# A change to a kernel

A Trainium2 kernel in Tile. Each change is traced through the code before it is run; then its result is given, and at the end why.

## The inputs

From the reference program:

~~~python
D_MODEL = 1024
BATCH = 1
SEQ = 256
DEPTH = 2
GRID_W = 64
CTX_LEN = 256
N_MIXERS = 2
N_A = (DEPTH + 1) // 2
N_B = DEPTH // 2
N_MOD = 9
D_FF = 2816
CONV_DIM = D_MODEL
CONV_W = 3
MLA_HEADS = 8
QK_NOPE = 128
QK_ROPE = 64
QK_HEAD = QK_NOPE + QK_ROPE
V_HEAD = 128
Q_LORA = 256
KV_LORA = 128
ROPE_BASE = 10000.0
QK_SCALE = QK_HEAD ** -0.5
Q_BLOCK = 128
EPS = 1e-6
kernel_name = "hybrid_shortconv_mla_macaron_dit"
_drawn_inputs = setup_inputs
def setup_inputs(seed: int = 0) -> dict:
    key = jax.random.key(seed)
    ks = jax.random.split(key, 24)
    f32 = jnp.float32
    def nrm(k, shape, scale):
        return jax.random.normal(k, shape, f32) * scale
    def gain(k, shape):
        return 1.0 + 0.1 * jax.random.normal(k, shape, f32)
    D = D_MODEL
    return {
        "x": nrm(ks[0], (BATCH, SEQ, D), 1.0),
        "c": nrm(ks[1], (BATCH, D), 1.0),
        "ctx": nrm(ks[2], (BATCH, CTX_LEN, D), 1.0),
        "c_ctx": nrm(ks[3], (D,), 1.0),
        "w_mod": nrm(ks[4], (DEPTH, D, N_MOD * D), 0.5 * D ** -0.5),
        "b_mod": nrm(ks[5], (DEPTH, N_MOD * D), 0.02),
        "g_norm": gain(ks[6], (DEPTH, 3, D)),
        "ffn_w1": nrm(ks[7], (DEPTH, 2, D, D_FF), D ** -0.5),
        "ffn_w3": nrm(ks[8], (DEPTH, 2, D, D_FF), D ** -0.5),
        "ffn_w2": nrm(ks[9], (DEPTH, 2, D_FF, D), D_FF ** -0.5),
        "sc_w_in": nrm(ks[10], (N_A, D, 3 * CONV_DIM), D ** -0.5),
        "sc_conv": nrm(ks[11], (N_A, CONV_W, CONV_DIM), CONV_W ** -0.5),
        "sc_w_out": nrm(ks[12], (N_A, CONV_DIM, D), CONV_DIM ** -0.5),
        "mla_w_a": nrm(ks[13], (N_B, D, Q_LORA + KV_LORA + QK_ROPE), D ** -0.5),
        "mla_g_qa": gain(ks[14], (N_B, Q_LORA)),
        "mla_w_uq": nrm(ks[15], (N_B, Q_LORA, MLA_HEADS * QK_HEAD), Q_LORA ** -0.5),
        "mla_g_kva": gain(ks[16], (N_B, KV_LORA)),
        "mla_w_ukv": nrm(ks[17], (N_B, KV_LORA, MLA_HEADS * (QK_NOPE + V_HEAD)), KV_LORA ** -0.5),
        "mla_g_q": gain(ks[18], (N_B, QK_HEAD)),
        "mla_g_k": gain(ks[19], (N_B, QK_HEAD)),
        "mla_w_o": nrm(ks[20], (N_B, MLA_HEADS * V_HEAD, D), (MLA_HEADS * V_HEAD) ** -0.5),
    }
def setup_inputs(seed=0):
    import zlib
    import numpy as np
    out = dict(_drawn_inputs(seed))
    spreads = {}
    factors = {'ctx': 3.897, 'mla_g_qa': 8.0, 'mla_g_kva': 8.0, 'mla_g_q': 8.0, 'mla_g_k': 8.0}
    for name, (base, spread) in spreads.items():
        noise = np.random.default_rng([zlib.crc32(name.encode()), seed]).standard_normal(out[name].shape)
        drawn = base * np.exp(spread * noise) if base else spread * noise
        out[name] = __import__('jax').numpy.asarray(drawn.astype(out[name].dtype))
    for name, factor in factors.items():
        out[name] = (out[name] * factor).astype(out[name].dtype)
    return out
~~~

## The kernel

This version passes the check below. Parts that the changes do not touch are left out, as marked.

~~~python
from contextlib import ExitStack, contextmanager
import numpy as np
import concourse.bass as bass
import concourse.tile as tile
from concourse import mybir
from concourse._compat import with_exitstack
F32 = mybir.dt.float32
F32R = mybir.dt.float32r
AF = mybir.ActivationFunctionType
ALU = mybir.AluOpType
AX = mybir.AxisListType
P = 128
D = 1024
ND = D // P
NLAT = 256
NCTX = 256
T = NLAT + NCTX
# ... lines 18 to 22 left out
GMAX = 8
HEADS = 8
QK_NOPE = 128
QK_ROPE = 64
QK_HEAD = QK_NOPE + QK_ROPE
V_HEAD = 128
Q_LORA = 256
KV_LORA = 128
QK_SCALE = QK_HEAD ** -0.5
KR_N = KV_LORA + QK_ROPE
FIRST_ORDER = """
g0 R0 h00 R1 r0 x0 g1 f0 l00 Y0 h01 l01 U0 A00 r1 x1 Y1 A0x f1 n1 a1 y1 h10 h11 l10 l11 U1 A10 h20 h21 l20 l21 U2 A20
n2 g2 r2 A01 x2 f2 a2 A11 n3 y2 a3 A21 y3 A02
g3 r3 A12 x3 f3 n4 a4 y4 h02 h03 l02 l03 A22 A03 A13 A23 n5 a5 y5 h12 h13 l12 l13 h22 h23 l22 l23 A04
g4 r4 A14 n6 x4 f4 a6 n7 y6 A24 A05 a7 y7 A15 A25 q Z A06 A07 A16 A17 A26 A27
"""
FIRST_MOD = ((0, 1), (1, 1), (2, 2), (4, 2), (6, 2))
MLA_ORDER = """L0 S Q01 Q00 Q02 L1 D0 D1 N0 T1 Q12 T0 D2 D3 Q10 D4 D5 Q11 D6 D7 R L2 L3 N1 X1 O0 U K00 T2 T3 V0 V1 X3 K10 O1 V2 V3 H K11 K01"""
FILL = (5, 14, 1, 6, 0)
EPS = 1e-6
GRID_W = 64
ROPE_BASE = 10000.0
LAT = (0, NLAT)
CTX = (NLAT, T)
# ... lines 47 to 52 left out
V_GQN = V_GKVA + 1
V_GKN = V_GQN + 1
V_GQR = V_GKN + 1
V_GKR = V_GQR + 64
V_N = V_GKR + 64
# ... lines 58 to 64 stand in the diff
WCOLS = 16 * P
NZ = NLAT + 2
ZCUT = 3
class Kern:
    def __init__(self, ctx, tc, a, out):
# ... lines 70 to 72 left out
        self.big = pool("big")
        self.wp = pool("wp", NB)
        self.rawp = pool("rawp", RAWB)
        self.tmp = pool("tmp", 2)
        self.psum = pool("psum", 8, space=bass.MemoryType.PSUM)
        self.n = 0
    def nm(self, s):
        self.n += 1
        return f"{s}_{self.n}"
    @contextmanager
    def in_order(self):
        traced = self.nc.cur_bb.bb.instructions
        last = traced[-1]
        yield
        traced = self.nc.cur_bb.bb.instructions
        at = next(k for k in reversed(range(len(traced))) if traced[k] is last) + 1
# ... lines 89 to 96 left out
    def mmps(self):
        return self.psum.tile([P, T], F32, tag="mm", name=self.nm("mm"))
    def plan(self):
        a = self.a
        u = []
        def ffn(l, s):
            for i, (f0, f1) in enumerate(PARTS):
                for f in range(f0, f1):
                    u.append((a["w13"][l, s, f], 16 * P))
                for d in range(ND // 2):
                    u.append((a[f"w2_{i}"][l, s, d], 2 * (f1 - f0) * P))
        ffn(0, 0)
        for ch in range(ND):
            u.append((a["cin_cu"][ch], 16 * P))
            u.append((a["cin_b"][ch], 8 * P))
        for i in range(ND // 2):
            u.append((a["cout"][i], 16 * P))
        ffn(0, 1)
        ffn(1, 0)
        u.append((a["waq"], ND * Q_LORA))
        u.append((a["wak"], ND * KR_N))
        for i in range(2):
            u.append((a["wuq"][i], HEADS * QK_HEAD))
        u.append((a["wukv"], 16 * P))
        for i in range(ND // 2):
            u.append((a["wo"][i], 16 * P))
# ... lines 123 to 129 left out
    def dma_to(self, j):
        while self.dma_pos < min(j, len(self.units)):
            ap, n = self.units[self.dma_pos]
            t = self.rawp.tile([P, WCOLS], F32, tag="raw", name=self.nm("raw"))
# ... lines 134 to 136 left out
    def wslot(self):
        return [self.wp.tile([P, WCOLS], F32R, tag=t, name=self.nm(t)) for t in ("wh", "wl")]
# ... lines 139 to 151 left out
    def conv_raw(self, j, raw, n, h, l, step):
        for b0 in range(0, n, step):
            b1 = min(b0 + step, n)
            self.nc.scalar.copy(h[:, b0:b1], raw[:, b0:b1])
            self.nc.vector.tensor_tensor(
                l[:, b0:b1], raw[:, b0:b1], h[:, b0:b1].bitcast(F32), ALU.subtract
# ... lines 158 to 160 left out
    def take(self):
        i = self.pos
        self.pos += 1
        return (i,) + self.ready.pop(i)
    def done(self, u, fine=False):
# ... lines 166 to 175 stand in the diff
    def group(self, ps, c, u, b0, x, ks):
        for n, k in enumerate(ks):
            self.mm3(ps, c, u, b0 + k, x, k, n == 0, n == len(ks) - 1)
    def split(self, src, h, l, scale=None):
        if scale is None:
            self.nc.scalar.copy(h, src)
            self.nc.vector.tensor_tensor(l, src, h.bitcast(F32), ALU.subtract)
        else:
            self.nc.scalar.activation(h, src, AF.Copy, scale=scale)
            self.nc.vector.scalar_tensor_tensor(l, src, scale, h.bitcast(F32), ALU.mult, ALU.subtract)
    def mod_setup(self):
# ... lines 187 to 191 left out
        for l in range(DEPTH):
            for js in ((0, 1), (2,), (3, 4), (5,), (6, 7), (8,)):
                for c in range(ND):
                    for j in js:
                        self.mod_order.append((l, j, c))
        self.mod_pos = NROW
        self.mod_dma = 0
        self.mod_tiles = {}
        self.credit = 0.0
# ... lines 201 to 210 stand in the diff
            self.mod_tiles[i] = t
            self.mod_dma += 1
    def mod_step(self):
        if self.mod_pos >= len(self.mod_order):
            return
# ... lines 216 to 221 left out
        self.mod_dma_to(i + 1)
        w = self.mod_tiles.pop(i)
        for cond in range(2):
            o = self.mod[:, l, m, cond:cond + 1]
            junk = self.gp.tile([P, D], F32, tag="junk", name=self.nm("junk"), bufs=1)
            ins = nc.vector.tensor_tensor_reduce(
                junk, w, self.crow[:, cond, :], 1.0, 0.0, ALU.mult, ALU.add, o
            )
            self.tc.keep_in_program_order(ins)
        if not self.hold:
            self.mod_dma_to(i + 1 + MODB)
        src, dst = self.mod[:, l, m, :], self.fin[:, l, m, :]
        if j in (1, 4, 7):
            g = V_GN + (l * 3 + j // 3) * ND + c
            nc.vector.tensor_scalar(dst, src, b, 1.0, ALU.add, ALU.add)
            nc.vector.tensor_scalar(dst, dst, self.vec[:, g:g + 1], None, ALU.mult)
        elif j in (2, 8):
            nc.vector.tensor_scalar(dst, src, b, 0.5, ALU.add, ALU.mult)
        else:
            nc.vector.tensor_scalar(dst, src, b, None, ALU.add)
# ... lines 242 to 252 left out
    def mod_copy(self, g):
        row = self.gp.tile([P, P], F32, tag="row", name=self.nm("row"), bufs=1)
        m = 2 * CP * FIRST_MOD[g][1]
        self.nc.scalar.copy(row[0:m, :], self.mrow[g][0:m, 0:P])
# ... lines 257 to 277 left out
    def f(self, l, j, c, cond):
        return self.fin[:, l, j * ND + c, cond:cond + 1]
# ... lines 280 to 286 left out
    def rsqrt(self, ss, n, w, out):
        nc = self.nc
        y = self.tmp.tile([P, T], F32, tag="t0", name=self.nm("ry"))
        m = self.tmp.tile([P, T], F32, tag="t1", name=self.nm("rm"))
        nc.scalar.activation(y[:, :w], ss, AF.Ln, bias=self.eps, scale=1.0 / n)
        nc.scalar.activation(y[:, :w], y[:, :w], AF.Exp, scale=-0.5)
        nc.vector.tensor_scalar(m[:, :w], ss, -0.5 / n, -0.5 * EPS, ALU.mult, ALU.add)
        q = self.tmp.tile([P, T], F32, tag="t2", name=self.nm("rq"), bufs=1)
        nc.vector.tensor_tensor(q[:, :w], y[:, :w], y[:, :w], ALU.mult)
        nc.vector.tensor_tensor(q[:, :w], q[:, :w], m[:, :w], ALU.mult)
        nc.vector.scalar_tensor_tensor(out, q[:, :w], 1.5, y[:, :w], ALU.add, ALU.mult)
    def square_acc(self, d, c):
        nc = self.nc
        sq = self.tmp.tile([P, T], F32, tag="sq", name=self.nm("sq"))
        nc.scalar.activation(sq[:, c[0]:c[1]], self.h[:, d, c[0]:c[1]], AF.Square)
        if d == ND - 1:
            return sq
        if d == 0:
            nc.gpsimd.tensor_copy(self.acc[:, c[0]:c[1]], sq[:, c[0]:c[1]])
        else:
            nc.gpsimd.tensor_tensor(
                self.acc[:, c[0]:c[1]], self.acc[:, c[0]:c[1]], sq[:, c[0]:c[1]], ALU.add
            )
        return sq
    def norm_stats(self, c, sq):
        nc = self.nc
        ss = self.mmps()
        o = ss[:, c[0]:c[1]]
        nc.tensor.matmul(o, self.ones, self.acc[:, c[0]:c[1]], start=True, stop=False)
        nc.tensor.matmul(o, self.ones, sq[:, c[0]:c[1]], start=False, stop=True)
        return ss
    def norm_apply(self, ss, c, l, j0, cond):
        w = c[1] - c[0]
        r = self.tmp.tile([P, T], F32, tag="rstd", name=self.nm("rstd"))
        self.rsqrt(ss[:, c[0]:c[1]], D, w, r[:, :w])
# ... lines 322 to 324 left out
    def norm_chunk(self, r, c, l, j0, cond, k, t=None):
        nc = self.nc
        w = c[1] - c[0]
        if t is None:
            t = self.tmp.tile([P, T], F32, tag="t0", name=self.nm("nt"))[:, :w]
            nc.vector.tensor_tensor(t, self.h[:, k, c[0]:c[1]], r, ALU.mult)
        u = self.tmp.tile([P, T], F32, tag="t1", name=self.nm("nu"))[:, :w]
        sh, a = self.f(l, j0, k, cond), self.f(l, j0 + 1, k, cond)
        yh, yl = self.yh[:, k, c[0]:c[1]], self.yl[:, k, c[0]:c[1]]
        nc.scalar.activation(yh, t, AF.Identity, bias=sh, scale=a)
# ... lines 335 to 347 stand in the diff
            if lo < hi:
                hh = self.h[:, d, lo:hi]
                self.nc.vector.scalar_tensor_tensor(
                    hh, ps[:, lo:hi], self.f(l, j, d, cond), hh, ALU.mult, ALU.add
                )
    def out_pair(self, u, x, ks, l, j, nxt, ctx_on):
        nk = len(ks)
        ds = (ND - 2, ND - 1)
        for e, d in enumerate(ds):
            ps = self.mmps()
            self.group(ps, LAT, u, e * nk, x, ks)
            self.residual(ps, d, LAT, l, j)
            sq = self.square_acc(d, LAT)
        self.new_y()
        cps = [self.mmps(), self.mmps()] if ctx_on else []
        steps = [(e, n) for e in range(len(cps)) for n in range(nk)]
        cut = 3 * nk // 4
        for e, n in steps[:cut]:
            self.mm3(cps[e], CTX, u, e * nk + ks[n], x, ks[n], n == 0, n == nk - 1)
        ss = self.norm_stats(LAT, sq)
        for e, n in steps[cut:]:
            self.mm3(cps[e], CTX, u, e * nk + ks[n], x, ks[n], n == 0, n == nk - 1)
        self.tc.keep_in_program_order(
            self.nc.scalar.preload_act_table_set("natural_log_exp_and_others"))
        self.norm_apply(ss, LAT, nxt[0], nxt[1], 0)
        self.pending = None
        if ctx_on:
            for e, d in enumerate(ds):
                self.residual(cps[e], d, CTX, l, j)
                sq2 = self.square_acc(d, CTX)
            self.pending = lambda: self.norm_apply(self.norm_stats(CTX, sq2), CTX, nxt[0], nxt[1], 1)
    def in_first(self, lat, ctx):
        for k in range(ND):
            for f in lat:
                f(k)
            if k == 1 and self.pending is not None:
                self.pending()
                self.pending = None
        for k in range(ND):
            for f in ctx:
                f(k)
    def by_k(self, c, ps, u, b0):
        return lambda k: self.mm3(ps, c, u, b0 + k, self.y, k, k == 0, k == ND - 1)
    def ffn_epi(self, p1, p3, g, f, w):
        nc = self.nc
        gh, gl = g
        s = self.tmp.tile([P, T], F32, tag="t3", name=self.nm("s"))
        nc.scalar.activation(s[:, :w], p1[:, :w], AF.Silu)
        nc.vector.tensor_tensor(s[:, :w], p3[:, :w], s[:, :w], ALU.mult)
        self.split(s[:, :w], gh[:, f, :w], gl[:, f, :w])
    def first_early(self, un, pss, g, l, j0):
        nc = self.nc
        def mms(ks):
            for k in ks:
                for u, pp in zip(un, pss):
                    for p, b in zip(pp, (0, ND)):
                        self.mm3(p, (0, NZ), u, b + k, self.z, k, k == 0, k == ND - 1)
        mms(range(ZCUT))
        ss = self.norm_stats(LAT, self.z_sq)
# ... lines 407 to 410 left out
        r = self.norm_apply(ss, LAT, l, j0, 0)
        for f, (p1, p3) in enumerate(pss):
            b = self.tmp.tile([P, 2], F32, tag="zb", name=self.nm("zb"))
            s = self.tmp.tile([P, T], F32, tag="t3", name=self.nm("zs"))[:, :NLAT]
            t = self.tmp.tile([P, T], F32, tag="sq", name=self.nm("zt"))[:, :NLAT]
            for i, p in enumerate((p1, p3)):
                nc.vector.tensor_copy(b[:, i:i + 1], p[:, NLAT:NLAT + 1])
            nc.vector.tensor_tensor(s, p1[:, :NLAT], r, ALU.mult)
            nc.scalar.activation(s, s, AF.Silu, bias=b[:, 0:1])
            nc.vector.tensor_tensor(t, p3[:, :NLAT], r, ALU.mult)
            nc.vector.scalar_tensor_tensor(s, t, b[:, 1:2], s, ALU.add, ALU.mult)
            self.split(s, g[0][:, f, :NLAT], g[1][:, f, :NLAT])
    def ffn(self, l, s, ctx_on, nxt, start=None, late=False):
        c = ALL if ctx_on else LAT
        w = c[1]
        us = w * 3 * ND / 2.37e3
        jg = 2 if s == 0 else 8
        for part, (f0, f1) in enumerate(PARTS):
            g = self.new_g()
            nf = f1 - f0
            first = 0
            if part == 0:
                first = 3 if start is not None else 2
                un, pss = [], []
                def more(n):
                    for _ in range(n):
                        un.append(self.take())
                        pss.append((self.mmps(), self.mmps()))
                if start is None:
# ... lines 440 to 443 left out
                if nxt is None:
                    self.first_early(un, pss, g, l, 6)
                elif start is not None:
                    start(un, pss, more)
                else:
                    self.in_first(mk(LAT), mk(CTX) if ctx_on else [])
                for f, (u, (p1, p3)) in enumerate(zip(un, pss)):
                    if nxt is not None:
                        self.ffn_epi(p1, p3, g, f, w)
                    self.done(u)
            for f in range(first, nf):
                u = self.take()
                p1, p3 = self.mmps(), self.mmps()
                self.group(p1, c, u, 0, self.y, range(ND))
                self.group(p3, c, u, ND, self.y, range(ND))
                self.ffn_epi(p1, p3, g, f, w)
                self.done(u)
                self.bg(2 * us)
            self.mod_need(l, (jg,))
            end = part == len(PARTS) - 1
            ks = list(range(nf))
            held = []
            for i in range(ND // 2):
                u = self.take()
                if end and i == 0 and nxt is not None:
                    self.mod_need(*nxt[2])
                if end and late and i >= ND // 2 - 2:
                    for e in range(2):
                        ps = self.mmps()
                        self.group(ps, LAT, u, e * nf, g, ks)
                        self.residual(ps, 2 * i + e, LAT, l, jg)
                        sq = self.square_acc(2 * i + e, LAT)
                    held.append(u)
                    self.late = held, g, ks, jg, sq
                    continue
                if end and i == ND // 2 - 1 and nxt is not None:
                    self.out_pair(u, g, ks, l, jg, nxt, ctx_on)
                    self.done(u, True)
                    continue
                for e in range(2):
                    d = 2 * i + e
                    ps = self.mmps()
                    self.group(ps, c, u, e * nf, g, ks)
                    self.residual(ps, d, c, l, jg)
                    if end:
                        if nxt is not None:
                            self.square_acc(d, c)
                        else:
                            self.nc.sync.dma_start(self.out[d], self.h[:, d, :NLAT])
                near = end and nxt is not None and i > 0
                self.done(u, near)
                self.bg(2 * us * nf / ND, near)
    def conv_epi(self, pc, pu, pb, z, ch):
        nc = self.nc
        cs = self.tmp.tile([P, T], F32, tag="t3", name=self.nm("cs"))
        cu = self.tmp.tile([P, T], F32, tag="t0", name=self.nm("cu"))
        o = self.tmp.tile([P, T], F32, tag="t1", name=self.nm("co"))
        nc.scalar.copy(cs, pc)
# ... lines 502 to 506 left out
        n = NLAT
        nc.vector.scalar_tensor_tensor(
            o3[:, :, 1:n], c3[:, :, 0:n - 1], w(0), o3[:, :, 1:n], ALU.mult, ALU.add
        )
        nc.vector.scalar_tensor_tensor(
            o3[:, :, 0:n - 1], c3[:, :, 1:n], w(2), o3[:, :, 0:n - 1], ALU.mult, ALU.add
        )
        nc.vector.tensor_tensor(o, pb, o, ALU.mult)
        self.split(o, z[0][:, ch, :], z[1][:, ch, :])
    def conv(self, l, nxt):
        z = self.new_g()
        for ch in range(ND):
            if ch != 1:
                ucu, ps = self.take(), [self.mmps() for _ in range(2)]
            else:
                ucu, ps = nxt_cu
            ub = self.take()
            ps.append(self.mmps())
            wb = ((ucu, 0), (ucu, ND), (ub, 0))
            if ch == 0:
                self.in_first([self.by_k(LAT, p, *w) for p, w in zip(ps, wb)], [])
                nxt_cu = self.take(), [self.mmps() for _ in range(2)]
                for p, b in zip(nxt_cu[1], (0, ND)):
                    self.group(p, LAT, nxt_cu[0], b, self.y, range(ND))
                self.in_first([], [self.by_k(CTX, p, *w) for p, w in zip(ps, wb)])
            else:
                for p, (u, b) in zip(ps, wb):
                    c = CTX if ch == 1 and u is ucu else ALL
                    self.group(p, c, u, b, self.y, range(ND))
            self.conv_epi(*ps, z, ch)
# ... lines 537 to 541 left out
        for i in range(ND // 2):
# ... lines 543 to 547 left out
            else:
                for e in range(2):
                    d = 2 * i + e
                    ps = self.mmps()
                    self.group(ps, ALL, u, e * ND, z, range(ND))
                    self.residual(ps, d, ALL, l, 5)
# ... lines 554 to 556 left out
    def rot(self, src, tt, tabs, out, nh):
        nc = self.nc
        n = nh * QK_ROPE
        z = self.tmp.tile([P, T], F32, tag="t3", name=self.nm("rz"))[:, :n]
        hv = lambda x: x.rearrange("p (h r) -> p h r", h=nh)
        tb = lambda t: t[:, tt:tt + 1, :].broadcast_to([P, nh, QK_ROPE])
# ... lines 563 to 565 left out
        for e in range(2):
            o = v4(out)[:, :, e, :]
            nc.gpsimd.tensor_tensor(o, o, v4(z)[:, :, 1 - e, :], ALU.add)
    def tiny_rsqrt(self, ss, n, cols, mp, keep=None):
        nc = self.nc
        ts = [mp.tile([P, 16], F32, tag=f"r{i}", name=self.nm("r"), bufs=4)[:, :cols] for i in range(3 if keep else 4)]
        if keep:
            ts.append(mp.tile([P, cols], F32, tag=keep, name=keep))
        y, m, q, o = ts
        nc.scalar.activation(y, ss, AF.Ln, bias=self.eps, scale=1.0 / n)
        nc.scalar.activation(y, y, AF.Exp, scale=-0.5)
        nc.vector.tensor_scalar(m, ss, -0.5 / n, -0.5 * EPS, ALU.mult, ALU.add)
        nc.vector.tensor_tensor(q, y, y, ALU.mult)
        nc.vector.tensor_tensor(q, q, m, ALU.mult)
        nc.vector.scalar_tensor_tensor(o, q, 1.5, y, ALU.add, ALU.mult)
        return o
    def sumsq(self, src, nh, w, out, scale=1.0):
        nc = self.nc
        for i in range(nh):
            j = self.tmp.tile([P, T], F32, tag="t2", name=self.nm("sj"), bufs=1)
# ... lines 586 to 588 left out
    def headsq(self, src, nh, out):
        nc = self.nc
        j = self.tmp.tile([P, T], F32, tag="sq", name=self.nm("hq"))
        nc.scalar.activation(j, src, AF.Square)
        nc.vector.tensor_reduce(out, j.rearrange("p (h r) -> p h r", h=nh), AX.X, ALU.add)
    def heads_acc(self, src, nh, out):
        j = self.tmp.tile([P, T], F32, tag="sq", name=self.nm("hq"))
        w = T // nh
        for i in range(nh):
            s = slice(i * w, (i + 1) * w)
            self.nc.scalar.activation(j[:, s], src[:, s], AF.Square, accum_out=out[:, i:i + 1])
    def mla(self, l, nxt, mp):
        nc = self.nc
# ... lines 602 to 609 stand in the diff
        b = nq + nq // 2
        cqT = [t[:, b:b + 2 * NLAT].rearrange("p (k t) -> p k t", k=2) for t in (arh, arl)]
        ckT = [t[:, b + 2 * NLAT:b + 2 * NLAT + T] for t in (arh, arl)]
        kn = mp.tile([P, 4, HEADS * P], F32, tag="kn", name="kn")
        krr = self.cst[:, P:].rearrange("p (t r) -> p t r", t=4)
        sskr = mp.tile([P, 4], F32, tag="sskr", name="sskr")
        gqk = mp.tile([P, 1], F32, tag="gqk", name="gqk")
        gq = self.vec[:, V_GQR:V_GQR + QK_ROPE]
        gk = self.vec[:, V_GKR:V_GKR + QK_ROPE]
        held, g, ks, jg, sq = self.late
        nk = len(ks)
        d0 = ND - 2 * len(held)
        cps = {}
        def out_step(d, n):
            if n == 0:
                cps[d] = self.mmps()
            self.mm3(cps[d], CTX, held[(d - d0) // 2], (d % 2) * nk + ks[n], g, ks[n], n == 0, n == nk - 1)
        def ctx_split(d):
            c = slice(*CTX)
            self.split(self.h[:, d, c], self.yh[:, d, c], self.yl[:, d, c], self.f(l, 4, d, 1))
        def out_end(d):
            self.residual(cps[d], d, CTX, l, jg)
            ctx_split(d)
            return self.square_acc(d, CTX)
        kv = []
        self.new_y()
        shc = [mp.tile([P, ND], F32R, tag=f"shc{i}", name=f"shc{i}") for i in range(2)]
        self.split(self.fin[:, l, 3 * ND:4 * ND, 1], *shc)
        for d in range(d0):
            ctx_split(d)
        steps = [(d, n) for d in range(d0, ND) for n in range(nk)]
        def fill(n):
            for _ in range(min(n, len(steps))):
                d, i = steps.pop(0)
                out_step(d, i)
                if i == nk - 1:
                    sqs[d] = out_end(d)
                    if d % 2:
                        self.done(held[(d - d0) // 2], d == d0 + 1)
# ... lines 649 to 652 left out
        ss = self.norm_stats(LAT, sq)
        fill(FILL[1])
        self.norm_apply(ss, LAT, l, 3, 0)
        ua = self.take()
        pc = [self.mmps() for _ in range(2)]
        def down(u, tt, c0, w, k):
            _, wh, wl = u
            ws = slice(k * w, (k + 1) * w)
            ts = slice(tt * P, (tt + 1) * P)
            o = (pa[tt] if c0 else pc[tt])[:, c0:c0 + w]
            mm(o, self.yh[:, k, ts], wh[:, ws], start=k == 0, stop=False)
            mm(o, self.yh[:, k, ts], wl[:, ws], start=False, stop=False)
            mm(o, self.yl[:, k, ts], wh[:, ws], start=False, stop=k == ND - 1)
        for k in range(ND):
            for tt in range(2):
                down(ua, tt, 0, Q_LORA, k)
            fill(FILL[2])
# ... lines 670 to 676 stand in the diff
        ct = {}
        ctok = self.tmp.tile([P, T], F32, tag="rstd", name=self.nm("ctok")).rearrange("p (t n) -> p t n", t=2)
        def part(tt, c0, w):
            if c0 and tt >= 2:
                return ctok[:, tt - 2, c0 - Q_LORA:c0 - Q_LORA + w]
            return (pa[tt] if c0 else pc[tt])[:, c0:c0 + w]
        def chain(tt, c0, w, n):
# ... lines 684 to 686 left out
            r = self.tiny_rsqrt(st, 1, 1, mp)
            t = self.tmp.tile([P, T], F32, tag="t0", name=self.nm("ta"))
            nc.vector.tensor_scalar(t[:, 0:w], p, r, None, ALU.mult)
            ct[tt, n] = t
        def chain_t(tt, w, n):
            if tt == 2:
                pk.append(self.mmps())
            for i in range(w // P):
                c = i * NLAT + tt * P
# ... lines 696 to 704 left out
        def ck_split(tt):
            s = slice((tt - 1) * P, (tt + 1) * P)
            self.split(pk[-1][:, s], ckT[0][:, s], ckT[1][:, s], v(V_GKVA))
        chain(0, 0, Q_LORA, 1)
        chain(1, 0, Q_LORA, 1)
        for k in range(ND):
            down(uk, 0, Q_LORA, KR_N, k)
            if k % 2:
                fill(FILL[4])
        for k in range(ND):
            down(uk, 1, Q_LORA, KR_N, k)
# ... lines 716 to 718 left out
        for i in range(2):
            s = slice(i * NLAT, (i + 1) * NLAT)
            self.split(pq[:, s], cqT[0][:, i, :], cqT[1][:, i, :], v(V_GQA + i))
        uq = [self.take(), self.take()]
        ss = self.mmps()
        for i in range(2):
            c = slice(NLAT + i * P, NLAT + (i + 1) * P)
            mm(ss[:, i:i + 1], self.acc[:, c], self.ones[:, 0:1], start=True, stop=False)
            mm(ss[:, i:i + 1], sqs[ND - 1][:, c], self.ones[:, 0:1], start=False, stop=True)
        rtok = self.tiny_rsqrt(ss[:, 0:2], D, 2, mp)
# ... lines 729 to 739 left out
        def q_mm(tt, piece):
            ts = slice(tt * P, (tt + 1) * P)
# ... lines 742 to 746 left out
            for k in range(2):
                _, wh, wl = uq[k]
# ... lines 749 to 767 left out
        def q_out(tt, src):
            ts = slice(tt * P, (tt + 1) * P)
# ... lines 770 to 777 left out
        def ctx_shift():
            pa.append(self.mmps())
            o = pa[2][:, 0:KR_N]
            _, wh, wl = uk
# ... lines 782 to 800 left out
        def kv_mm(tt, piece):
            ts = slice(tt * P, (tt + 1) * P)
            p = self.mmps()
            _, wh, wl = kv
            s = slice(piece * T, (piece + 1) * T)
            mm(p, ckT[0][:, ts], wh[:, s], start=True, stop=False)
            mm(p, ckT[0][:, ts], wl[:, s], start=False, stop=False)
            mm(p, ckT[1][:, ts], wh[:, s], start=False, stop=True)
            return p
        def v_tile(tt):
            for i in range(2):
                p = kv_mm(tt, 2 + i)
                s = slice(i * T, (i + 1) * T)
                self.split(p, vv[0][:, tt, s], vv[1][:, tt, s])
        def k_pair(t2, e):
            tts = (2 * t2, 2 * t2 + 1)
            st = small(8, "sk")
            ps = []
            for i, tt in enumerate(tts):
                ps.append(kv_mm(tt, e))
                self.headsq(ps[i], 4, st[:, 4 * i:4 * i + 4])
            s2 = st.rearrange("p (t h) -> p t h", t=2)
            nc.vector.tensor_tensor(
                s2, s2, sskr[:, 2 * t2:2 * t2 + 2].unsqueeze(2).broadcast_to([P, 2, 4]), ALU.add)
            r = self.tiny_rsqrt(st, QK_HEAD, 8, mp)
            for i, tt in enumerate(tts):
                rh = r[:, 4 * i:4 * i + 4].unsqueeze(2)
                nc.vector.tensor_tensor(
                    kn[:, tt, e * T:(e + 1) * T].rearrange("p (h r) -> p h r", h=4),
                    ps[i].rearrange("p (h r) -> p h r", h=4),
                    rh.broadcast_to([P, 4, P]), ALU.mult)
                ks = self.h[:, 2 * tt + e, NLAT:].rearrange("p (h r) -> p h r", h=4)
                nc.gpsimd.tensor_tensor(
                    ks, krr[:, tt:tt + 1, :].broadcast_to([P, 4, QK_ROPE]),
                    rh.broadcast_to([P, 4, QK_ROPE]), ALU.mult)
        src = {}
        def step(op, *n):
            if op == "Q":
                q_mm(*n)
            elif op == "L":
                kv_chain(*n)
            elif op == "T":
                chain_t(n[0], KV_LORA, 0)
            elif op == "X":
                ck_split(*n)
            elif op == "R":
                ctx_norm()
            elif op == "S":
                ctx_shift()
            elif op == "D":
# ... lines 851 to 858 stand in the diff
                q_out(n[0], src[n[0]])
            elif op == "K":
                k_pair(*n)
            elif op == "V":
                v_tile(*n)
            elif op == "H":
# ... lines 865 to 867 left out
        vv = []
        hp = QK_ROPE
        kts, pts, ps = {}, {}, {}
        def keys(j):
            kts[j] = kt = self.wslot()
            for i in range(3):
                tp = self.mmps()
                for tt in range(4):
                    if i < 2:
                        src = kn[:, tt, (2 * j + i) * P:(2 * j + i + 1) * P]
                    else:
                        src = self.h[:, 2 * tt + j // 2, NLAT + (j % 2) * P:NLAT + (j % 2 + 1) * P]
                    nc.tensor.transpose(tp[:, tt * P:(tt + 1) * P], src, self.ident)
                s = slice(i * T, (i + 1) * T)
                self.split(tp, kt[0][:, s], kt[1][:, s])
        def scores(i):
# ... lines 884 to 886 left out
            sl = slice(e * hp, (e + 1) * hp)
            ns = slice(e * T, (e + 1) * T)
            rs = slice(2 * T, 3 * T)
            qs = slice(qb * P, (qb + 1) * P)
# ... lines 891 to 893 left out
            mm(S, qn[0], kt[0][:, ns], start=True, stop=False)
            mm(S, qn[0], kt[1][:, ns], start=False, stop=False)
            mm(S, qn[1], kt[0][:, ns], start=False, stop=False)
            mm(S, qp[0], kt[0][sl, rs], start=False, stop=False)
            mm(S, qp[0], kt[1][sl, rs], start=False, stop=False)
            mm(S, qp[1], kt[0][sl, rs], start=False, stop=True)
            ps[i] = p = self.tmp.tile([P, T], F32, tag=("t0", "t1")[qb], name=self.nm("p"))
# ... lines 901 to 907 left out
        def probs(i):
# ... lines 909 to 912 left out
            p = ps.pop(i)
# ... lines 914 to 916 left out
            qs = slice(qb * P, (qb + 1) * P)
            pv = [x[:, e * 4 * NLAT:(e + 1) * 4 * NLAT].rearrange("p (k t) -> p k t", k=4) for x in pts[j]]
            self.split(tp.rearrange("p (k t) -> p k t", k=4), pv[0][:, :, qs], pv[1][:, :, qs])
        def values(hd):
            j, e = hd // 2, hd % 2
            pv = [x[:, e * 4 * NLAT:(e + 1) * 4 * NLAT].rearrange("p (k t) -> p k t", k=4) for x in pts[j]]
            o = self.mmps()[:, :NLAT]
            vs = slice(hd * P, (hd + 1) * P)
            for t in range(4):
                mm(o, vv[0][:, t, vs], pv[0][:, t, :], start=t == 0, stop=False)
                mm(o, vv[0][:, t, vs], pv[1][:, t, :], start=False, stop=False)
                mm(o, vv[1][:, t, vs], pv[0][:, t, :], start=False, stop=t == 3)
# ... lines 929 to 935 stand in the diff
                keys(i // 4 + 1)
            if i + 2 < n:
                scores(i + 2)
            if i % 2 == 0 and i:
                values(i // 2 - 1)
            if i == n - 1:
                u = self.take()
                po = [self.mmps() for _ in range(2)]
                for e, p in enumerate(po):
                    for k in range(4):
                        self.mm3(p, LAT, u, e * ND + k, ot, k, k == 0, False)
            probs(i)
            if i == n - 5:
                first = kv[0] + 1
                self.conv_unit(first)
        values(HEADS - 1)
        for i in range(1, NB):
            self.conv_unit(first + i)
        z = mp.tile([P, 2, ND, NZ], F32R, tag="kn", name="z")
        zh, zl = self.z = z[:, 0], z[:, 1]
        js, ja = nxt[1], nxt[1] + 1
        self.split(self.fin[:, l, js * ND:(js + 1) * ND, :], zh[:, :, NLAT:], zl[:, :, NLAT:])
        for i in range(ND // 2):
            if i:
                u = self.take()
            for e in range(2):
                d = 2 * i + e
                if i:
                    p = self.mmps()
                    self.group(p, LAT, u, e * ND, ot, range(ND))
                else:
                    p = po[e]
                    for k in range(4, ND):
                        self.mm3(p, LAT, u, e * ND + k, ot, k, False, k == ND - 1)
                self.residual(p, d, LAT, l, 5)
                self.split(self.h[:, d, :NLAT], zh[:, d, :NLAT], zl[:, d, :NLAT], self.f(l, ja, d, 0))
                self.z_sq = self.square_acc(d, LAT)
            self.done(u, i > 1)
    def build(self):
        nc, a = self.nc, self.a
        self.plan()
        self.cT = self.const.tile([P, ND, 2], F32, name="cT")
        self.vec = self.const.tile([P, V_N], F32, name="vec")
        self.cst = self.const.tile([P, P + 4 * QK_ROPE], F32, name="cst")
# ... lines 980 to 982 left out
        self.h = self.big.tile([P, ND, T], F32, tag="h", name="h")
# ... lines 984 to 988 left out
        with self.tc.tile_pool(name="gp", bufs=1) as gp:
            self.gp = gp
            self.mod_setup()
            first = self.in_order()
            first.__enter__()
# ... lines 994 to 997 left out
            def load(i):
                if i % 2 == 0:
                    self.stage = self.rawp.tile([P, WCOLS], F32, tag="raw", name=self.nm("raw"))
# ... lines 1001 to 1003 left out
                b = slice(i // 3 * 4 * P, (i // 3 + 1) * 4 * P)
                nc.sync.dma_start(t, src[:, :, b])
            self.mod_dma_to(2)
            load(0)
            nc.sync.dma_start(self.vec, a["vec"])
            nc.sync.dma_start(self.cst, a["cst"])
            self.mod_dma_to(4)
            load(1)
            load(2)
            self.mod_dma_to(12)
            for i in (3, 4, 5):
                load(i)
            self.mod_dma_to(16)
            self.dma_pos = 3
            self.crow = gp.tile([P, 2, D], F32, name="crow")
            cf = self.crow.rearrange("p a b -> p (a b)")
            nc.sync.dma_start(cf, a["cc"].broadcast_to([P, 2 * D]))
            self.cTp = gp.tile([P, ND, CP], F32, name="cTp")
            nc.vector.memset(self.cTp, 0.0)
            nc.scalar.activation(self.cTp[:, :, 0:2], self.cT, AF.Silu)
            self.new_y()
            for d in range(ND):
                sq = self.tmp.tile([P, T], F32, tag=("sq", "t3", "t0", "t1")[d % 4], name=self.nm("sq"))
                nc.scalar.activation(sq, self.h[:, d, :], AF.Square)
                if d == 0:
                    sq0 = sq
                else:
                    nc.vector.tensor_tensor(self.acc, sq0 if d == 1 else self.acc, sq, ALU.add)
            r = self.tmp.tile([P, T], F32, tag="rstd", name=self.nm("rstd"))
            ry, rm = [self.tmp.tile([P, T], F32, tag=t, name=self.nm("r")) for t in ("t0", "t1")]
            rq = self.tmp.tile([P, T], F32, tag="t2", name=self.nm("rq"), bufs=1)
            nc.scalar.preload_act_table_set("natural_log_exp_and_others")
            halves = [slice(*c) for c in (LAT, CTX)]
            ss = []
            for c in halves:
                ss.append(self.mmps()[:, c])
                nc.tensor.matmul(ss[-1], self.ones, self.acc[:, c], start=True, stop=True)
            for o, c in zip(ss, halves):
                nc.scalar.activation(ry[:, c], o, AF.Ln, bias=self.eps, scale=1.0 / D)
                nc.scalar.activation(ry[:, c], ry[:, c], AF.Exp, scale=-0.5)
            nts = {}
            nts[0] = self.tmp.tile([P, T], F32, tag="t0", name=self.nm("nt"))
            def rstd(i):
                c, o = halves[i], ss[i]
                nc.vector.tensor_scalar(rm[:, c], o, -0.5 / D, -0.5 * EPS, ALU.mult, ALU.add)
                nc.vector.tensor_tensor(rq[:, c], ry[:, c], ry[:, c], ALU.mult)
                nc.vector.tensor_tensor(rq[:, c], rq[:, c], rm[:, c], ALU.mult)
                nc.vector.scalar_tensor_tensor(r[:, c], rq[:, c], 1.5, ry[:, c], ALU.add, ALU.mult)
                nc.vector.tensor_tensor(nts[0][:, c], self.h[:, 0, c], r[:, c], ALU.mult)
            nus = {}
            def nt(k):
                nts[k] = self.tmp.tile([P, T], F32, tag="t0", name=self.nm("nt"))
                nc.vector.tensor_tensor(nts[k], self.h[:, k, :], r, ALU.mult)
            def nu(k):
                u = nus[k] = self.tmp.tile([P, T], F32, tag="t1", name=self.nm("nu"))
# ... lines 1059 to 1062 left out
                nc.scalar.copy(self.yh[:, k, :], u)
            def yl(k):
                nc.vector.tensor_tensor(self.yl[:, k, :], nus[k], self.yh[:, k, :].bitcast(F32), ALU.subtract)
            order = FIRST_ORDER.split()
            slots = {}
            def piece(op, j, p):
# ... lines 1069 to 1073 left out
                b = slice(b, b + 4 * P)
                if op == "h":
                    nc.scalar.copy(h[:, b], raw)
                else:
                    nc.vector.tensor_tensor(l[:, b], raw, h[:, b].bitcast(F32), ALU.subtract)
            def run(ops, un=None, pss=None, more=None):
                for op in ops:
                    k = int(op[1:2] or 0)
                    k2 = int(op[2:3].strip("x") or 0)
                    o = op[0]
                    if o == "g":
                        self.mod_rows(k)
                    elif o == "r":
                        self.mod_copy(k)
                    elif o == "x":
                        self.mod_turn(k)
                    elif o == "f":
                        self.mod_fin(k)
                    elif o == "R":
                        rstd(k)
                    elif o == "q":
                        nc.scalar.preload_act_table_set("silu_and_others")
                        for i in range(2):
                            nc.scalar.activation(self.crow[:, i], self.crow[:, i], AF.Silu)
                    elif o == "m":
                        self.mod_step()
                    elif o in "hl":
                        piece(o, k, k2)
                    elif o == "n":
                        nt(k)
                    elif o == "a":
                        nu(k)
                    elif o == "y":
                        yl(k)
                    elif o == "Y":
                        c = (LAT, CTX)[k]
                        self.norm_chunk(r[:, halves[k]], c, 0, 0, k, 0, nts[0][:, halves[k]])
                    elif o == "U":
                        more(1)
                    elif o == "A":
                        for c in ((CTX,) if op == "A0x" else (LAT,) if k2 == 0 and k == 0 else (ALL,)):
                            for p, b in zip(pss[k], (0, ND)):
                                self.mm3(p, c, un[k], b + k2, self.y, k2, k2 == 0 and c != CTX, k2 == ND - 1)
                    elif o == "Z":
# ... lines 1118 to 1120 left out
            def start(un, pss, more):
                run(order[cut:], un, pss, more)
                first.__exit__(None, None, None)
# ... lines 1124 to 1129 left out
        with self.tc.tile_pool(name="mp", bufs=1) as mp:
            self.mla(1, (1, 6, (1, (6, 7))), mp)
# ... lines 1132 to 1137 left out
def _tables():
    nf = QK_ROPE // 4
# ... lines 1140 to 1173 left out
    for i, (f0, f1) in enumerate(PARTS):
# ... lines 1175 to 1214 left out
~~~

## The check

Each version is built for the chip and then run in the instruction-level simulator with its race detector on. The run must end, and the outputs must be finite and agree with the reference within bounds. A version can fail by a data race, a semaphore race, a deadlock, NaN or inf, wrong values, a read of memory that it has not written, or a refusal by the build. The simulator fills memory that was never written with NaN and refuses most reads of bytes that still belong to an earlier tile. Tile gives a tile its slot at its first write; tiles of one tag take their slots in the order in which the code first writes them, while other ready work may be reordered; a deadlock over slots is found when the kernel is built.

## Change 1, to the kernel above

~~~diff
--- before.py
+++ after.py
@@ -58,7 +58,7 @@
 NB = 3
 RAWB = 2
 MODB = 4
-EARLY = ("gh", "gl", None, "gh")
+EARLY = (0, 1, None, 0)
 NROW = 16
 CP = 32
 MOD_US = 8.0
@@ -166,10 +166,15 @@
         self.conv_unit(u[0] + NB, fine)
     def mm3(self, ps, c, u, b, x, k, start, stop):
         _, wh, wl = u
-        xh, xl = x
+        xh, xl = x[:2]
         o = ps[:, c[0]:c[1]]
         b = slice(b * P, (b + 1) * P)
         mm = self.nc.tensor.matmul
+        n = c[1] - c[0]
+        if len(x) == 3 and n <= T // 2:
+            mm(o, wl[:, b], xh[:, k, c[0]:c[1]], start=start, stop=False)
+            mm(o.unsqueeze(1).broadcast_to([P, 2, n]), wh[:, b], x[2][:, :, k, c[0]:c[1]], start=False, stop=stop)
+            return
         mm(o, wh[:, b], xh[:, k, c[0]:c[1]], start=start, stop=False)
         mm(o, wl[:, b], xh[:, k, c[0]:c[1]], start=False, stop=False)
         mm(o, wh[:, b], xl[:, k, c[0]:c[1]], start=False, stop=stop)
@@ -201,10 +206,10 @@
     def mod_dma_to(self, j):
         while self.mod_dma < min(j, len(self.mod_order)):
             i = self.mod_dma
-            if i < 16 and EARLY[i // 4]:
-                if i % 4 == 0:
-                    self.early = self.big.tile([P, 4, D], F32, tag=EARLY[i // 4], name=self.nm("early"))
-                t = self.early[:, i % 4, :]
+            if i < 16 and EARLY[i // 4] is not None:
+                if i == 0:
+                    self.early = self.big.tile([P, 2, 4, D], F32, tag="g", name=self.nm("early"))
+                t = self.early[:, EARLY[i // 4], i % 4, :]
             else:
                 t = self.gp.tile([P, D], F32, tag="wm", name=self.nm("wm"), bufs=MODB)
             self.nc.sync.dma_start(t, self.a["wmod"][i])
@@ -335,13 +340,12 @@
         nc.vector.tensor_scalar(u, t, a, sh, ALU.mult, ALU.add)
         nc.vector.tensor_tensor(yl, u, yh.bitcast(F32), ALU.subtract)
     def new_y(self):
-        self.yh = self.big.tile([P, ND, T], F32R, tag="yh", name=self.nm("yh"))
-        self.yl = self.big.tile([P, ND, T], F32R, tag="yl", name=self.nm("yl"))
-        self.y = (self.yh, self.yl)
+        y = self.big.tile([P, 2, ND, T], F32R, tag="y", name=self.nm("y"))
+        self.yh, self.yl = y[:, 0], y[:, 1]
+        self.y = (self.yh, self.yl, y)
     def new_g(self):
-        gh = self.big.tile([P, GMAX, T], F32R, tag="gh", name=self.nm("gh"))
-        gl = self.big.tile([P, GMAX, T], F32R, tag="gl", name=self.nm("gl"))
-        return gh, gl
+        g = self.big.tile([P, 2, GMAX, T], F32R, tag="g", name=self.nm("g"))
+        return g[:, 0], g[:, 1], g
     def residual(self, ps, d, c, l, j):
         for cond, r in ((0, LAT), (1, CTX)):
             lo, hi = max(c[0], r[0]), min(c[1], r[1])
@@ -602,8 +606,8 @@
         v = lambda i: self.vec[:, i:i + 1]
         mm = nc.tensor.matmul
         small = lambda n, tag: mp.tile([P, n], F32, tag=tag, name=self.nm(tag), bufs=4)
-        arh = self.big.tile([P, GMAX * T], F32R, tag="gh", name="arh")
-        arl = self.big.tile([P, GMAX * T], F32R, tag="gl", name="arl")
+        ar = self.big.tile([P, 2, GMAX * T], F32R, tag="g", name="ar")
+        arh, arl = ar[:, 0], ar[:, 1]
         nq = HEADS * NLAT
         q = [t[:, 0:nq].rearrange("p (h t) -> p h t", h=HEADS) for t in (arh, arl)]
         qr = [t[:, nq:nq + nq // 2].rearrange("p (h t) -> p h t", h=HEADS // 2) for t in (arh, arl)]
@@ -670,7 +674,8 @@
         fill(FILL[3])
         self.done(ua)
         uk = self.take()
-        kv.extend((uk[0] + 3, *(mp.tile([P, WCOLS], F32R, tag=f"ot{i}", name=f"kv{i}") for i in range(2))))
+        kvt = mp.tile([P, 2, WCOLS], F32R, tag="ot", name="kv")
+        kv.extend((uk[0] + 3, kvt[:, 0], kvt[:, 1]))
         self.conv_to(*kv)
         pa = [self.mmps() for _ in range(2)]
         pq, pk = self.mmps(), [self.mmps()]
@@ -851,8 +856,8 @@
                 ctx_down(*n)
             elif op == "U":
                 self.pos += 1
-                ts = [self.big.tile([P, ND, T], F32R, tag=tg, name="v" + tg) for tg in ("yh", "yl")]
-                vv.extend(t.rearrange("p a b -> p (a b)").rearrange("p (k n) -> p k n", k=4) for t in ts)
+                vy = self.big.tile([P, 2, 4, ND * T // 4], F32R, tag="y", name="vy")
+                vv.extend((vy[:, 0], vy[:, 1]))
             elif op == "N":
                 src[n[0]] = q_norm(*n)
             elif op == "O":
@@ -929,7 +934,8 @@
             self.split(o, ot[0][:, hd, :], ot[1][:, hd, :])
         for op in MLA_ORDER.split():
             step(op[0], *(int(x) for x in op[1:]))
-        ot = [mp.tile([P, HEADS, NLAT], F32R, tag=f"ot{i}", name=f"ot{i}") for i in range(2)]
+        ott = mp.tile([P, 2, HEADS, NLAT], F32R, tag="ot", name="ot")
+        ot = (ott[:, 0], ott[:, 1], ott)
         n = 2 * HEADS
         for i in range(n):
             if i % 4 == 1 and i + 4 < n:
~~~

### Trace

1. The diff, hunk by hunk:
- `EARLY` becomes `(0, 1, None, 0)`: half indices instead of the tags `gh`, `gl`, `gh`.
- `mm3` takes `x[:2]`. When `x` has three members and `n <= 256`, it issues two matmuls, the second with a step-0 output dimension of size 2.
- `mod_dma_to` makes one `[P, 2, 4, D]` tile of tag `g` at `i == 0` and picks a half through `EARLY[i // 4]`.
- `new_y` makes one tile of tag `y` and a three-member tuple. `new_g` makes one tile of tag `g` and returns three members.
- `mla` arena: tag `g`, halves `arh` and `arl`.
- `kvt`: tag `ot`, `[P, 2, WCOLS]`.
- `vy`: tag `y`, `[P, 2, 4, 1024]`.
- `ott`: tag `ot`, and `ot` becomes a three-member tuple.

2. Sizes. Per partition, old `gh` and `gl` are 8*512*4 = 16384 bytes each, and the new `g` is 32768. The early tile is 2*4*1024*4 = 32768, the arena 2*4096*4 = 32768, and `y` and `vy` 32768 each. `kvt` is 2*2048*4 = 16384 and `ott` is 2*8*256*4 = 16384, as the two 8192-byte `ot0` and `ot1` were. The total does not grow, so space closes.

3. `EARLY` truth test. The old test was `if ... EARLY[i // 4]`. Index 0 would be false under it, but the new test is `is not None`, so rows 0..3 do take the early tile. Rows 8..11 take `wm`, whose four slots match `MODB = 4`.

4. Early rows by hand. i = 0..3 write `early[:, 0, 0..3]`, i = 4..7 write `early[:, 1, 0..3]`, and i = 12..15 write `early[:, 0, 0..3]` again. Is anything reading rows 0..3 before row 12 is traced? In `build`, the calls are `self.mod_dma_to(2)`, `(4)`, `(12)`, `(16)`, and all of them precede `def run`, whose `"g"` op calls `self.mod_rows(k)`. The first op in `FIRST_ORDER` is `g0`, so those reads are traced after the DMA for row 15. Earlier, rows 12..15 were a separate tile of tag `gh`, whose first write waited for the release of the first tile, so the later-traced reads of rows 0..3 still had their own data. Now they are one tile: a read traced after both writes depends on the later write. `mod_tiles[0]` and `mod_tiles[12]` name the same bytes, and a consumer of row 0 gets row 12's weights. The body of `mod_rows` is left out, but `self.mod_tiles[i] = t` is the only printed record of where a row lies, and both entries alias. That would give finite wrong modulation for four of the first rows, if the build reaches a run.

5. `mm3`, three-member form. For LAT, n = 256, and `x[2][:, :, k, 0:256]` is `[128, 2, 256]`, 512 moving columns. The output names 256 PSUM columns twice, 1024 bytes within one 2 KiB bank. The products are `wl*xh`, `wh*xh` and `wh*xl`, the same three as before, if the second pass adds onto the first. The first matmul has `start=start` and covers all 256 columns, so the written bits are set before the repeated output. The Trainium skill's page on PSUM describes accumulation per element where the bit is set, but does not say what happens when one matmul names an element twice. This stays open. The operands are legal in memory: moving in SBUF, output in PSUM, 512 columns at most.

6. Which callers take that form? `self.y` has three members, so `by_k` on LAT and CTX takes it. `self.z` has two members and `(0, NZ)` is 258 columns, so `first_early` keeps the old form. ALL is 512 columns and keeps it too. `ot` has three members on LAT and takes the new form. In the i == n - 1 prelude, k = 0 starts the group and k = 1..3 do not; the closing k = 7 stops it. The start and stop flags are right.

7. Three-member tuples elsewhere: which code unpacks them? `conv_epi` uses `z[0]`, `z[1]`, and `first_early` uses `g[0]`, `g[1]`; both close. `mla` uses `self.late = held, g, ks, jg, sq` with `g` as one object, then hands it to `mm3`, which slices. `values` uses `ot[0]` and `ot[1]`. Then `ffn_epi` has:
   `gh, gl = g`
   and its callers in `ffn` pass `g = self.new_g()`, now `return g[:, 0], g[:, 1], g`. That is three values for two names.

8. Is `ffn_epi` changed by some hunk? The hunk at old line 335 starts at new 340 (offset +5) and shrinks by one line, and the next hunk is 602 to 606 (offset +4). No hunk lies between them, and `ffn_epi` stands in that stretch, so it is unaltered.

9. Is it reached? `build` drives the first feed-forward with `start`. In `ffn`, part 0, after `start(un, pss, more)`, the loop over three `un` entries tests `if nxt is not None: self.ffn_epi(p1, p3, g, f, w)`. The call line in `build` is left out. Even without it, the loop `for f in range(first, nf)` calls `self.ffn_epi` unconditionally, in every feed-forward with more units than `first`. Python raises "too many values to unpack (expected 2)" while the kernel is being traced, before any scheduling.

10. Remaining merges. `kvt` precedes `ott` under tag `ot`. `ott` gets its first write in `values`; `kv` is read last in `kv_mm` during `MLA_ORDER`, before the loop over heads. The slot frees as it did with two tags. `vy` follows the last `y` under one tag; `ctx_shift` and the down steps precede `U`, at least in `MLA_ORDER`. No cycle shows in the printed lines.

11. Weighing. The unpack in `ffn_epi` is certain on every schedule and is met while the program is traced. The aliased early rows would give wrong values, and the twice-named PSUM output is uncertain, but both need a run. The forecast is that the build stops with a Python error and no kernel results.

Verdict before the run: the build refuses it (chance of passing: 3 in 100).

### Result

The version was refused by the build.

~~~text
AssertionError: Matmult output 0 (mm_33_233): the access pattern [[512, 128], [0, 2], [1, 256]] ([step, count] pairs, steps in elements) names some elements more than once. No semaphore wait can go between two writes of one instruction, and bass does not define which of them stays (an accumulating DMA loses additions). Name each element once, or split the instruction into several, each waiting for the one before to complete.
  line 451, in ffn: start(un, pss, more)
  line 1128, in start: run(order[cut:], un, pss, more)
  line 1122, in run: self.mm3(p, c, un[k], b + k2, self.y, k2, k2 == 0 and c != CTX, k2 == ND - 1)
  line 176, in mm3: mm(o.unsqueeze(1).broadcast_to([P, 2, n]), wh[:, b], x[2][:, :, k, c[0]:c[1]], start=False, stop=stop)
~~~

## Why change 1 failed

Another version passed the same check. Against the failing version (the hunks that bear on the fault; 4 others are left out):

~~~diff
--- before.py
+++ after.py
@@ -31,7 +31,7 @@
 QK_SCALE = QK_HEAD ** -0.5
 KR_N = KV_LORA + QK_ROPE
 FIRST_ORDER = """
-g0 R0 h00 R1 r0 x0 g1 f0 l00 Y0 h01 l01 U0 A00 r1 x1 Y1 A0x f1 n1 a1 y1 h10 h11 l10 l11 U1 A10 h20 h21 l20 l21 U2 A20
+g0 R0 h00 R1 r0 x0 g1 d0 f0 l00 Y0 h01 l01 U0 A00 r1 x1 Y1 A0x f1 n1 a1 y1 h10 h11 l10 l11 U1 A10 h20 h21 l20 l21 U2 A20
 n2 g2 r2 A01 x2 f2 a2 A11 n3 y2 a3 A21 y3 A02
 g3 r3 A12 x3 f3 n4 a4 y4 h02 h03 l02 l03 A22 A03 A13 A23 n5 a5 y5 h12 h13 l12 l13 h22 h23 l22 l23 A04
 g4 r4 A14 n6 x4 f4 a6 n7 y6 A24 A05 a7 y7 A15 A25 q Z A06 A07 A16 A17 A26 A27
@@ -170,17 +170,21 @@
         o = ps[:, c[0]:c[1]]
         b = slice(b * P, (b + 1) * P)
         mm = self.nc.tensor.matmul
-        n = c[1] - c[0]
-        if len(x) == 3 and n <= T // 2:
-            mm(o, wl[:, b], xh[:, k, c[0]:c[1]], start=start, stop=False)
-            mm(o.unsqueeze(1).broadcast_to([P, 2, n]), wh[:, b], x[2][:, :, k, c[0]:c[1]], start=False, stop=stop)
-            return
         mm(o, wh[:, b], xh[:, k, c[0]:c[1]], start=start, stop=False)
         mm(o, wl[:, b], xh[:, k, c[0]:c[1]], start=False, stop=False)
         mm(o, wh[:, b], xl[:, k, c[0]:c[1]], start=False, stop=stop)
     def group(self, ps, c, u, b0, x, ks):
         for n, k in enumerate(ks):
             self.mm3(ps, c, u, b0 + k, x, k, n == 0, n == len(ks) - 1)
+    def pair(self, ps, u, b0, x, ks, first=None, last=None):
+        _, wh, wl = u
+        first = ks[0] if first is None else first
+        last = ks[-1] if last is None else last
+        mm = self.nc.tensor.matmul
+        for k in ks:
+            b = slice((b0 + k) * P, (b0 + k + 1) * P)
+            mm(ps.rearrange("p (s t) -> p s t", s=2), wh[:, b], x[2][:, :, k, 0:NLAT], start=k == first, stop=False)
+            mm(ps[:, 0:NLAT], wl[:, b], x[0][:, k, 0:NLAT], start=False, stop=k == last)
     def split(self, src, h, l, scale=None):
         if scale is None:
             self.nc.scalar.copy(h, src)
@@ -346,6 +350,10 @@
     def new_g(self):
         g = self.big.tile([P, 2, GMAX, T], F32R, tag="g", name=self.nm("g"))
         return g[:, 0], g[:, 1], g
+    def pair_residual(self, ps, d, l, j):
+        hh = self.h[:, d, 0:NLAT]
+        for s in (slice(NLAT, T), slice(0, NLAT)):
+            self.nc.vector.scalar_tensor_tensor(hh, ps[:, s], self.f(l, j, d, 0), hh, ALU.mult, ALU.add)
     def residual(self, ps, d, c, l, j):
         for cond, r in ((0, LAT), (1, CTX)):
             lo, hi = max(c[0], r[0]), min(c[1], r[1])
@@ -394,11 +402,23 @@
         return lambda k: self.mm3(ps, c, u, b0 + k, self.y, k, k == 0, k == ND - 1)
     def ffn_epi(self, p1, p3, g, f, w):
         nc = self.nc
-        gh, gl = g
+        gh, gl = g[:2]
         s = self.tmp.tile([P, T], F32, tag="t3", name=self.nm("s"))
         nc.scalar.activation(s[:, :w], p1[:, :w], AF.Silu)
         nc.vector.tensor_tensor(s[:, :w], p3[:, :w], s[:, :w], ALU.mult)
         self.split(s[:, :w], gh[:, f, :w], gl[:, f, :w])
+    def pair_epi(self, p1, p3, g, f):
+        nc = self.nc
+        ss = []
+        for p, t in ((p1, "t3"), (p3, "sq")):
+            s = self.tmp.tile([P, T], F32, tag=t, name=self.nm("s"))[:, :NLAT]
+            nc.scalar.copy(s, p[:, NLAT:T])
+            nc.vector.tensor_tensor(s, p[:, 0:NLAT], s, ALU.add)
+            ss.append(s)
+        s, t = ss
+        nc.scalar.activation(s, s, AF.Silu)
+        nc.vector.tensor_tensor(s, t, s, ALU.mult)
+        self.split(s, g[0][:, f, :NLAT], g[1][:, f, :NLAT])
     def first_early(self, un, pss, g, l, j0):
         nc = self.nc
         def mms(ks):
@@ -1019,7 +1046,6 @@
             self.mod_dma_to(12)
             for i in (3, 4, 5):
                 load(i)
-            self.mod_dma_to(16)
             self.dma_pos = 3
             self.crow = gp.tile([P, 2, D], F32, name="crow")
             cf = self.crow.rearrange("p a b -> p (a b)")
@@ -1087,7 +1113,9 @@
                     k = int(op[1:2] or 0)
                     k2 = int(op[2:3].strip("x") or 0)
                     o = op[0]
-                    if o == "g":
+                    if o == "d":
+                        self.mod_dma_to(16)
+                    elif o == "g":
                         self.mod_rows(k)
                     elif o == "r":
                         self.mod_copy(k)
~~~

The message rejects the output operand of the second matmul in `mm3`: `o.unsqueeze(1).broadcast_to([P, 2, n])`. Its pattern is `[[512, 128], [0, 2], [1, 256]]`, so the step-0 dimension names the same 256 columns twice, once for `wh*xh` and once for `wh*xl`. The change counted on the second pass adding onto the first inside one instruction.

The branch is taken because `self.y` now has three members and `n` is 256, so `n <= T // 2` holds. The traceback runs from `start` through `run` to the `"A"` op. The call is likely that of `A00`, which uses LAT and stands before `A0x` in `FIRST_ORDER`. All this is met while the first feed-forward is still being traced.

The deciding rule comes from the message: one instruction may name each output element only once. The skill pages state such a rule for DMA destinations, not for a matmul output.

The repair deletes the branch and restores three plain matmuls in `mm3`. `pair` keeps the 512-column stream but writes it to `ps.rearrange("p (s t) -> p s t", s=2)`, 2 × 256 distinct columns, which is one 2048-byte bank. `wl*xh` goes into the lower half, and `pair_residual` or `pair_epi` adds the halves on other engines. That cures the overlap rather than hiding it.

On a chip. The build refuses this version, so no program exists and nothing reaches a chip.

The trace in hindsight. The forecast was right. The cause behind it was wrong: step 9 rested on `gh, gl = g`, but `start(un, pss, more)` runs before any `ffn_epi`, and the assertion fires there.

Step 5 found the true lines, 256 columns named twice, then left them open. Step 6 did not list the `"A"` op in `run`, the caller that was refused.

Step 11 is false in "the twice-named PSUM output is uncertain, but both need a run": the build itself refuses that output.

The unpack fault is real by the code but not run; the passing version has `gh, gl = g[:2]`. Step 4's aliased early rows are also not run. The passing version moves `mod_dma_to(16)` behind `g1`; that those reads cover the first four rows is likely, since `mod_rows` is left out.

To carry over. When a change folds two accumulating matmuls into one by a step-0 dimension on the PSUM output, check whether any output element is named twice, since the builder refuses that. Then order several certain tracing faults by which call is made first.
